# A change to a kernel

A Trainium2 kernel in Tile. Each change is traced through the code before it is run; then its result is given, and at the end why.

## The inputs

From the reference program:

~~~python
D_MODEL = 1024
BATCH = 1
SEQ = 1024
DEPTH = 1
D_MIX = D_MODEL
D_SSM = D_MIX // 2
D_ATTN = D_MIX // 2
SSM_GROUP_CH = 16
SSM_GROUPS = D_SSM // SSM_GROUP_CH
SSM_STATE = 64
HEAD_DIM = 64
N_HEADS = D_ATTN // HEAD_DIM
KV_HEADS = 2
Q_PER_KV = N_HEADS // KV_HEADS
WINDOW = 128
BLOCK = 128
D_PLE = 256
EPS = 1e-6
SPLIT_SIZES = (D_SSM, D_SSM, N_HEADS * HEAD_DIM, KV_HEADS * HEAD_DIM, KV_HEADS * HEAD_DIM, D_ATTN)
SPLIT_IDX = tuple(int(s) for s in np.cumsum(SPLIT_SIZES)[:-1])
D_IN = sum(SPLIT_SIZES)
kernel_name = "hymba_s5_swa_sink_alibi_layer"
_first_inputs = setup_inputs
_narrow_inputs = setup_inputs
~~~

The reference program's inputs, by name, type and shape:

~~~text
x: float32 [1, 1024, 1024]
p: float32 [1, 1, 1024, 256]
pre_norm_g: float32 [1, 1024]
w_in: float32 [1, 1024, 2304]
ssm_lam_re: float32 [1, 32, 64]
ssm_lam_im: float32 [1, 32, 64]
ssm_log_step: float32 [1, 32]
ssm_b_re: float32 [1, 32, 64, 16]
ssm_b_im: float32 [1, 32, 64, 16]
ssm_c_re: float32 [1, 32, 16, 64]
ssm_c_im: float32 [1, 32, 16, 64]
ssm_d: float32 [1, 512]
ssm_w_glu: float32 [1, 512, 512]
ssm_b_glu: float32 [1, 512]
attn_sinks: float32 [1, 8]
w_out: float32 [1, 1024, 1024]
post_norm_g: float32 [1, 1024]
pl_w_proj: float32 [1, 256, 1024]
pl_w_gate: float32 [1, 1024, 1024]
pl_b_gate: float32 [1, 1024]
~~~

## The kernel

This version passes the check below. Parts that the changes do not touch are left out, as marked.

~~~python
import math
from contextlib import ExitStack
from functools import partial
import numpy as np
import concourse.bass as bass
import concourse.tile as tile
from concourse import mybir
from concourse.masks import make_identity
F32 = mybir.dt.float32
F32R = mybir.dt.float32r
I32 = mybir.dt.int32
AF = mybir.ActivationFunctionType
ALU = mybir.AluOpType
AX = mybir.AxisListType
PSUM = bass.MemoryType.PSUM
DRAM = bass.MemoryType.DRAM
P = 128
D = 1024
T = 1024
KT = D // P
HALF = 512
G = 32
N = 64
PC = 16
CH = 8
NC = T // CH
EPS = 1e-6
HEADS = 8
NB = T // P
AHEAD = 20
BUFS = dict(t4=4, w_st=2, w_hi=4, w_lo=4, ta=2, mt=1, m=1, w=2, sw=2, qt=2, tz=2, co=2, si=2, u=2, e0=2, e1=1,
            coef=2, t7=2, stat=12, ps_mm=4, ps_tab=2, ps_w=1, ps_y=1)
MAGIC = 1.5 * 2.0**23
TWO_PI = 2.0 * math.pi
def _split_const(value, bits):
    m, e = math.frexp(value)
    return math.ldexp(math.floor(math.ldexp(m, bits)), e - bits)
PI_1 = _split_const(TWO_PI, 9)
PI_2 = _split_const(TWO_PI - PI_1, 11)
PI_3 = TWO_PI - PI_1 - PI_2
LN2_1 = _split_const(math.log(2.0), 11)
LN2_2 = math.log(2.0) - LN2_1
def layer_kernel(
    tc, x_in, xT, xS, pT, w_in, w_glu, w_out, w_gate, w_proj, vecs, sinks,
    lam_re, lam_im, log_step, bc, ssm_d, out,
):
    nc = tc.nc
    V, S, Q, PE = nc.vector, nc.scalar, nc.gpsimd, nc.tensor
    with ExitStack() as top:
        cp = top.enter_context(tc.tile_pool(name="const", bufs=1))
        mp = top.enter_context(tc.tile_pool(name="main", bufs=1))
        pp = top.enter_context(tc.tile_pool(name="psum", bufs=4, space=PSUM))
        dp = top.enter_context(tc.tile_pool(name="scratch", bufs=1, space=DRAM))
        w_in012 = [mp.tile([P, KT, P], F32, name="w_in012", tag="t4", bufs=BUFS["t4"]) for _ in range(3)]
        vec = cp.tile([P, 28], F32, name="vec")
        nc.scalar.dma_start(out=vec, in_=vecs)
        for i in range(3):
            nc.scalar.dma_start(out=w_in012[i][:, 0], in_=w_in[i][:, 0])
        ident = cp.tile([P, P], F32, name="ident")
        make_identity(nc, ident)
        g_pre, g_post = vec[:, 0:8], vec[:, 8:16]
        hb_gate = cp.tile([P, 8], F32, name="hb_gate")
        hb_glu = cp.tile([P, 4], F32, name="hb_glu")
        def t16(shape, dt, name):
            return mp.tile(shape, dt, name=name, tag="t16", bufs=7)
        def t4(shape, dt, name):
            return mp.tile(shape, dt, name=name, tag="t4", bufs=BUFS["t4"])
        def t2(shape, dt, name, tag):
            return mp.tile(shape, dt, name=name, tag=tag, bufs=BUFS[tag])
        def bank(tag, shape=(P, 512)):
            return pp.tile(list(shape), F32, name="ps_" + tag, tag=tag, bufs=BUFS["ps_" + tag])
        def split_to(hi, lo, t):
            S.activation(hi, t, AF.Copy)
            V.tensor_tensor(out=lo, in0=t, in1=hi.bitcast(F32), op=ALU.subtract)
        def load_part(hi, lo, src, ks, st=None):
            if st is None:
                st = t2([P, ks.stop - ks.start, P], F32, "w_st", "w_st")
            i = nc.sync.dma_start(out=st, in_=src[:, ks])
            split_to(hi, lo, st)
            return i
        w_last = []
        def load_split(src, kt):
            w = []
            for k in range(0, kt, 4):
                n = min(4, kt - k)
                hi = t2([P, n, P], F32R, "w_hi", "w_hi")
                lo = t2([P, n, P], F32R, "w_lo", "w_lo")
                w_last[:] = [load_part(hi, lo, src, slice(k, k + n))]
                w.append((hi, lo))
            return w
        def products(ps, w, act, ks, first=True, last=True):
            ah, al = act
            for n, (kw, ka) in enumerate(ks):
                wh, wl = (t[:, kw % 4, :] for t in w[kw // 4])
                f, l = first and n == 0, last and n == len(ks) - 1
                for h, o in enumerate(ps):
                    yield PE.matmul(o, lhsT=wh, rhs=ah(ka, h), start=f, stop=False)
                for h, o in enumerate(ps):
                    yield PE.matmul(o, lhsT=wh, rhs=al(ka, h), start=False, stop=False)
                for h, o in enumerate(ps):
                    yield PE.matmul(o, lhsT=wl, rhs=ah(ka, h), start=False, stop=l)
        def product(*args, **kw):
            for _ in products(*args, **kw):
                pass
        def by_half(tiles, n=4):
            return lambda k, h: tiles[k // n][:, k % n, h * HALF : (h + 1) * HALF]
        def over_partitions(sumsq, others):
            ps = bank("w")
            for t in range(8):
                PE.matmul(ps[:, t : t + 1], lhsT=sumsq[:, t * P : (t + 1) * P],
                          rhs=ones_col, start=True, stop=True)
                next(others, None)
            return ps[:, 0:8]
        def row_rstd(sums, name, between):
            v = cp.tile([P, 8], F32, name=name + "v")
            V.tensor_scalar(out=v, in0=sums, scalar1=1.0 / D, scalar2=EPS, op0=ALU.mult, op1=ALU.add)
            r = cp.tile([P, 8], F32, name=name + "r")
            V.tensor_scalar(out=r.bitcast(I32), in0=v.bitcast(I32), scalar1=-0.5, scalar2=float(0x5F3759DF), op0=ALU.mult, op1=ALU.add)
            V.tensor_scalar(out=v, in0=v, scalar1=-0.5, scalar2=None, op0=ALU.mult)
            e = cp.tile([P, 8], F32, name=name + "e")
            for _ in range(3):
                V.tensor_tensor(out=e, in0=r, in1=r, op=ALU.mult)
                V.tensor_tensor(out=e, in0=e, in1=v, op=ALU.mult)
                last = V.scalar_tensor_tensor(out=r, in0=e, scalar=1.5, in1=r, op0=ALU.add, op1=ALU.mult)
            if between:
                between(last)
            rb = t4([P, T], F32, name + "b")
            for h in range(2):
                pb = bank("yw"[h])
                for t in range(4):
                    PE.transpose(pb[:, t * P : (t + 1) * P],
                                 r[:, 4 * h + t : 4 * h + t + 1].broadcast_to([P, P]), ident)
                S.copy(out=rb[:, h * HALF : (h + 1) * HALF], in_=pb)
            return rb
        ones_col = cp.tile([P, 1], F32, name="ones_col")
        V.memset(ones_col, 1.0)
        S.activation(cp.tile([P, 1], F32, name="first"), ones_col, AF.Copy)
        V.tensor_scalar(out=hb_gate, in0=vec[:, 16:24], scalar1=0.5, scalar2=None, op0=ALU.mult)
        V.tensor_scalar(out=hb_glu, in0=vec[:, 24:28], scalar1=0.5, scalar2=None, op0=ALU.mult)
        x_hi = [t16([P, 4, T], F32R, f"x_hi{i}") for i in range(2)]
        x_lo = [t16([P, 4, T], F32R, f"x_lo{i}") for i in range(2)]
        xact = (by_half(x_hi), by_half(x_lo))
        x_st = t16([P, 4, T], F32, "x_st")
        x_sq = t16([P, 4, D], F32, "x_sq")
        sums = cp.tile([P, 8], F32, name="sums")
        def place(k):
            return (x_st if k < 4 else x_sq)[:, k % 4, :]
        def load_x(k, t=slice(0, T)):
            st, hi, lo = place(k)[:, t], x_hi[k // 4][:, k % 4, t], x_lo[k // 4][:, k % 4, t]
            i = nc.sync.dma_start(out=st, in_=xT[k * P : (k + 1) * P, t])
            S.activation(hi, st, AF.Copy, scale=g_pre[:, k : k + 1])
            V.scalar_tensor_tensor(out=lo, in0=st, scalar=g_pre[:, k : k + 1],
                                   in1=hi.bitcast(F32), op0=ALU.mult, op1=ALU.subtract)
            return i
        def square_x(t):
            sq = place(t)
            i = nc.sync.dma_start(out=sq, in_=x_in[t * P : (t + 1) * P, :])
            S.activation(sq, sq, AF.Square, accum_out=sums[:, t : t + 1])
            return i
        u_dr = [dp.tile([P, CH, NC], F32, name=f"u_dr{c}") for c in range(4)]
        y_dr = [dp.tile([P, CH, NC], F32, name=f"y_dr{c}") for c in range(4)]
        z_dr = [dp.tile([P, CH, NC], F32, name=f"z_dr{c}") for c in range(4)]
        def by_step(t):
            return t.rearrange("p (c j) -> p c j", j=CH)
        def evac_u(c, ps):
            u_sb = t4([P, CH, NC], F32, "u_sb")
            for h, o in enumerate(ps):
                V.tensor_tensor(
                    out=u_sb[:, :, h * 64 : (h + 1) * 64].rearrange("p j c -> p c j"),
                    in0=by_step(o), in1=by_step(rstd[:, h * HALF : (h + 1) * HALF]), op=ALU.mult)
            nc.sync.dma_start(out=u_dr[c], in_=u_sb)
        def psum_pair(tag="mm"):
            return [bank(tag) for _ in range(2)]
        warm = bank("y")
        for _ in range(21):
            PE.transpose(warm[:, 0:P], ident, ident)
        w012 = []
        for i in range(2):
            w012.append([(t2([P, 4, P], F32R, "w_hi", "w_hi"), t2([P, 4, P], F32R, "w_lo", "w_lo")) for _ in range(2)])
        w2 = t16([P, 2, KT, P], F32R, "w_2")
        w012.append([(w2[:, 0, 4 * i : 4 * i + 4], w2[:, 1, 4 * i : 4 * i + 4]) for i in range(2)])
        ps012 = [psum_pair(), psum_pair(), psum_pair("tab")]
        def load_w(i, a, b):
            hi, lo = (t[:, a % 4 : a % 4 + b - a] for t in w012[i][a // 4])
            st = w_in012[i][:, a:b]
            if a:
                nc.sync.dma_start(out=st, in_=w_in[i][:, a:b])
            split_to(hi, lo, st)
        with tc.manual_schedule(engines={mybir.EngineType.Activation, mybir.EngineType.DVE}):
            load_x(0, slice(0, HALF))
            load_w(0, 0, 1)
            load_w(1, 0, 1)
            load_w(2, 0, 1)
            load_x(0, slice(HALF, T))
            for i in range(3):
                load_w(i, 1, 4)
        for k in (1, 2, 3):
            early = load_x(k)
        for i in range(3):
            load_w(i, 4, KT)
        for k in range(4, KT):
            load_x(k)
        for t in range(8):
            loaded = square_x(t)
        def first_tiles(lo, hi):
            for h in range(2 if lo == 0 else 0):
                for i in range(3):
                    product([ps012[i][h]], w012[i], tuple(lambda k, _, f=f: f(k, h) for f in xact), [(0, 0)], last=False)
            for k in range(max(lo, 1), hi):
                for i in range(3):
                    product(ps012[i], w012[i], xact, [(k, k)], first=k == 0, last=k == KT - 1)
        chain, u_first = [], []
        with tc.manual_schedule(engines={mybir.EngineType.PE}):
            first_tiles(0, 4)
        def fourth_tile(ins):
            chain.append(ins)
            first_tiles(4, KT)
            with tc.high_priority():
                for ps in ps012:
                    u_sb = t4([P, CH, NC], F32, "u_sb")
                    for h, o in enumerate(ps):
                        S.copy(out=u_sb[:, :, h * 64 : (h + 1) * 64].rearrange("p j c -> p c j"), in_=by_step(o))
                    u_first.append(u_sb)
            w3.extend(load_split(w_in[3], KT))
            ps3.extend(psum_pair())
            product(ps3, w3, xact, [(k, k) for k in range(5)], last=False)
        w3, ps3 = [], []
        with tc.manual_schedule(engines={mybir.EngineType.PE}):
            with tc.high_priority():
                rstd = row_rstd(sums, "pre", fourth_tile)
            product(ps3, w3, xact, [(k, k) for k in range(5, KT)], first=False)
        with tc.high_priority():
            for c, u_sb in enumerate(u_first):
                V.tensor_tensor(out=u_sb, in0=u_sb, in1=rstd.rearrange("p (c j) -> p j c", j=CH), op=ALU.mult)
                nc.sync.dma_start(out=u_dr[c], in_=u_sb)
        def project(m):
            w = load_split(w_in[m], KT)
            ps = psum_pair()
            product(ps, w, xact, [(k, k) for k in range(KT)])
            return ps
        carved, carved_n = [], list(range(4))
        def small(shape, name):
            n = math.prod(shape[1:])
            if not carved or carved[1] + n > 512:
                carved[:] = [t2([P, 512], F32, "setup", ("co", "co", "si", "si")[carved_n.pop(0)]), 0]
            t = carved[0][:, carved[1] : carved[1] + n]
            carved[1] += n
            return t if len(shape) == 2 else t.rearrange("p (a b) -> p a b", b=shape[2])
        def kept(shape, name):
            return cp.tile(shape, F32, name=name)
        sgn = cp.tile([P, 1], F32, name="sgn")
        V.memset(sgn[0:64], -1.0)
        V.memset(sgn[64:128], 1.0)
        setup_loads = ExitStack()
        setup_loads.enter_context(tc.issue_after(early.ins))
        lam = small([P, 2, G], "lam")
        lst = small([P, G], "lst")
        for h in range(2):
            r = slice(64 * h, 64 * h + 64)
            nc.sync.dma_start(out=lam[r, 0, :], in_=lam_re)
            nc.sync.dma_start(out=lam[r, 1, :], in_=lam_im)
        nc.sync.dma_start(out=lst, in_=log_step.broadcast_to([P, G]))
        ddt = cp.tile([P, G], F32, name="ddt")
        nc.sync.dma_start(out=ddt, in_=ssm_d)
        setup_loads.close()
        def ts(o, i, s1, s2=None, op0=ALU.mult, op1=ALU.add):
            if s2 is None:
                V.tensor_scalar(out=o, in0=i, scalar1=s1, scalar2=None, op0=op0)
            else:
                V.tensor_scalar(out=o, in0=i, scalar1=s1, scalar2=s2, op0=op0, op1=op1)
        def tt(o, a, b, op):
            V.tensor_tensor(out=o, in0=a, in1=b, op=op)
        def stt(o, a, s, b, op0, op1):
            V.scalar_tensor_tensor(out=o, in0=a, scalar=s, in1=b, op0=op0, op1=op1)
        def exp_exact(x, n, name, minus_one=None):
            ts(x, x, -87.0, 88.0, ALU.max, ALU.min)
            t = small([P, n], name + "t")
            kf = small([P, n], name + "k")
            ts(t, x, 1.0 / math.log(2.0), MAGIC + 127.0)
            ts(kf, t, -(MAGIC + 127.0), None, ALU.add)
            V.tensor_scalar(out=t.bitcast(I32), in0=t.bitcast(I32), scalar1=23, scalar2=None,
                            op0=ALU.logical_shift_left)
            stt(x, kf, -LN2_1, x, ALU.mult, ALU.add)
            stt(x, kf, -LN2_2, x, ALU.mult, ALU.add)
            p = kf
            ts(p, x, 1.0 / 5040.0)
            for d in (720.0, 120.0, 24.0, 6.0, 2.0, 1.0):
                stt(p, p, 1.0 / d, x, ALU.add, ALU.mult)
            e = small([P, n], name + "e")
            stt(e, p, 1.0, t, ALU.add, ALU.mult)
            if minus_one is not None:
                tt(p, p, t, ALU.mult)
                stt(minus_one, t, -1.0, p, ALU.add, ALU.add)
            return e
        step = exp_exact(lst, G, "st")
        ab = small([P, 2, G], "ab")
        tt(ab, lam, step.unsqueeze(1).broadcast_to([P, 2, G]), ALU.mult)
        ea = small([P, 2, G], "ea")
        ts(ea[:, 0, :], ab[:, 0, :], 1.0)
        ts(ea[:, 1, :], ab[:, 0, :], float(CH))
        em1 = small([P, 2 * G], "em1")
        ee = exp_exact(ea.rearrange("p a g -> p (a g)"), 2 * G, "ex", em1)
        r8 = kept([P, G], "r8")
        V.tensor_copy(out=r8, in_=ee[:, G : 2 * G])
        NA = 8
        ang = small([P, NA, G], "ang")
        ts(ang[:, 0, :], ab[:, 1, :], 1.0)
        for j in range(NA - 1):
            ts(ang[:, 1 + j, :], ab[:, 1, :], float(CH * 2**j))
        rot = small([P, NA, G], "rot")
        ts(rot, ang, 1.0 / TWO_PI, MAGIC)
        ts(rot, rot, -MAGIC, None, ALU.add)
        for c in (PI_1, PI_2, PI_3):
            stt(ang, rot, -c, ang, ALU.mult, ALU.add)
        ts(ang, ang, -3.1415925, 3.1415925, ALU.max, ALU.min)
        sn = small([P, NA, G], "sn")
        S.activation(sn, ang, AF.Sin)
        cm = rot
        S.activation(cm, ang, AF.Sin, scale=0.5)
        tt(cm, cm, cm, ALU.mult)
        ts(cm, cm, -2.0)
        cs = small([P, NA, G], "cs")
        ts(cs, cm, 1.0, None, ALU.add)
        setup_rest = ExitStack()
        setup_rest.enter_context(tc.issue_after(chain[0].ins))
        L_re = kept([P, 9, G], "L_re")
        L_im = kept([P, 9, G], "L_im")
        V.memset(L_re[:, 0, :], 1.0)
        V.memset(L_im[:, 0, :], 0.0)
        tt(L_re[:, 1, :], ee[:, 0:G], cs[:, 0, :], ALU.mult)
        tt(L_im[:, 1, :], ee[:, 0:G], sn[:, 0, :], ALU.mult)
        f1 = small([P, G], "f1")
        f2 = small([P, G], "f2")
        co_re = small([P, G], "co_re")
        co_im = small([P, G], "co_im")
        num = small([P, G], "num")
        den = small([P, G], "den")
        tt(num, em1[:, 0:G], cs[:, 0, :], ALU.mult)
        tt(num, num, cm[:, 0, :], ALU.add)
        tt(den, lam[:, 0, :], lam[:, 0, :], ALU.mult)
        tt(f1, lam[:, 1, :], lam[:, 1, :], ALU.mult)
        tt(den, den, f1, ALU.add)
        V.reciprocal(out=den, in_=den)
        tt(f1, num, lam[:, 0, :], ALU.mult)
        tt(f2, L_im[:, 1, :], lam[:, 1, :], ALU.mult)
        tt(co_re, f1, f2, ALU.add)
        tt(co_re, co_re, den, ALU.mult)
        tt(f1, L_im[:, 1, :], lam[:, 0, :], ALU.mult)
        tt(f2, num, lam[:, 1, :], ALU.mult)
        tt(co_im, f1, f2, ALU.subtract)
        tt(co_im, co_im, den, ALU.mult)
        def cmul(o_re, o_im, a_re, a_im, b_re_, b_im_, shape, name):
            n = math.prod(shape[1:])
            def temp(tag):
                return t2([P, n], F32, name, tag).rearrange("p (a b) -> p a b", b=shape[2])
            t1, t2_, t3, t4_ = (temp(t) for t in ("qt", "qt", "w", "w"))
            tt(t1, a_re, b_re_, ALU.mult)
            tt(t2_, a_im, b_im_, ALU.mult)
            tt(t3, a_re, b_im_, ALU.mult)
            tt(t4_, a_im, b_re_, ALU.mult)
            tt(o_re, t1, t2_, ALU.subtract)
            tt(o_im, t3, t4_, ALU.add)
        def powers(lo, n, by):
            def b(t):
                return t[:, by : by + 1, :].broadcast_to([P, n, G])
            cmul(L_re[:, by + lo : by + lo + n, :], L_im[:, by + lo : by + lo + n, :],
                 L_re[:, lo : lo + n, :], L_im[:, lo : lo + n, :], b(L_re), b(L_im), [P, n, G], f"L{by}")
        powers(1, 1, 1)
        powers(1, 2, 2)
        powers(1, 4, 4)
        LB_re_, LB_im_ = (kept([P, G, CH], n) for n in ("LB_re", "LB_im"))
        LB_re, LB_im = (t.rearrange("p g k -> p k g") for t in (LB_re_, LB_im_))
        ts(LB_re[:, CH - 1, :], co_re, 1.0)
        ts(LB_im[:, CH - 1, :], co_im, 1.0)
        for n in (1, 2, 4):
            a, b = slice(CH - n, CH), slice(CH - 2 * n, CH - n)
            cmul(LB_re[:, b, :], LB_im[:, b, :], LB_re[:, a, :], LB_im[:, a, :],
                 L_re[:, n : n + 1, :].broadcast_to([P, n, G]), L_im[:, n : n + 1, :].broadcast_to([P, n, G]), [P, n, G], f"LB{n}")
        V.tensor_scalar(out=LB_re_, in0=LB_re_, scalar1=sgn[:, 0:1], scalar2=-1.0, op0=ALU.mult, op1=ALU.mult)
        ts(L_im, L_im, sgn[:, 0:1])
        setup_rest.close()
        nsn = sn
        ts(nsn, sn, sgn[:, 0:1])
        e0 = [t2([P, G, 16], F32, "e0", "e0") for _ in range(2)]
        e1 = t2([P, 2, G, 8], F32, "e1", "e1")
        e1 = [e1[:, 0], e1[:, 1]]
        for e, base, levels in ((e0, 1, 4), (e1, 5, 3)):
            Q.memset(e[0][:, :, 0:1], 1.0)
            Q.memset(e[1][:, :, 0:1], 0.0)
            V.tensor_copy(out=e[0][:, :, 1], in_=cs[:, base, :])
            V.tensor_copy(out=e[1][:, :, 1], in_=nsn[:, base, :])
            for l in range(1, levels):
                n = 2**l
                w_re = cs[:, base + l, :].unsqueeze(2).broadcast_to([P, G, n])
                w_im = nsn[:, base + l, :].unsqueeze(2).broadcast_to([P, G, n])
                cmul(e[0][:, :, n : 2 * n], e[1][:, :, n : 2 * n], e[0][:, :, 0:n], e[1][:, :, 0:n],
                     w_re, w_im, [P, G, n], f"e{base}_{l}")
        GB = 4
        WID = GB * NC
        def big(name, tag):
            return t2([P, WID], F32, name, tag)
        t7_dr = dp.tile([G // GB, GB, PC, 2 * CH, PC], F32, name="t7_dr")
        zero = t2([GB * PC, CH * PC], F32, "zero", "u")
        Q.memset(zero, 0.0)
        with tc.issue_after(loaded.ins):
            nc.sync.dma_start(out=t7_dr[:, :, :, 0:CH, :].rearrange("c g q k n -> (g q) c (k n)"),
                                in_=zero.unsqueeze(1).broadcast_to([GB * PC, G // GB, CH * PC]))
        last = cp.tile([P, PC], F32, name="last")
# ... lines 409 to 411 left out
        def of_in(L, c):
            return L[:, c * GB : c * GB + GB, :].unsqueeze(2).broadcast_to([P, GB, PC, CH])
        def of_out(L, c):
            return L[:, 1 : 1 + CH, c * GB : c * GB + GB].rearrange("p k g -> p g k").unsqueeze(3).broadcast_to([P, GB, CH, PC])
        def view_in(t):
            return t.rearrange("p (g q k) -> p g q k", k=CH, q=PC)
        def view_out(t):
            return t.rearrange("p (g k q) -> p g k q", k=CH, q=PC)
        def ev(t):
            return t.rearrange("p (g a b) -> p g a b", a=8, b=16)
        def per_in(b, n):
            return b["coef"][:, :, n, :].unsqueeze(3).broadcast_to([P, GB, PC, CH])
        def per_out(b, n):
            return b["coef"][:, :, n, :].unsqueeze(2).broadcast_to([P, GB, CH, PC])
        def inputs(b):
            c = b["c"]
            gs = slice(c * GB, (c + 1) * GB)
            U = b["U"] = t2([P, GB, NC], F32, "U", "u")
            nc.sync.dma_start(out=U, in_=u_dr[c // 2][(c % 2) * 64 : (c % 2) * 64 + 64].rearrange("(g q) j c -> (q j) g c", q=PC))
            coef = b["coef"] = t2([P, GB, 4, PC], F32, "coef", "coef")
            with tc.issue_after(loaded.ins):
                nc.sync.dma_start(out=coef, in_=bc[:, gs])
            t1, mt = big("t1", "ta"), big("mt", "mt")
            b["mt"] = mt
# ... lines 436 to 443 left out
        def into_states(b):
            c, U, coef, m, mt = (b[n] for n in ("c", "U", "coef", "m", "mt"))
            gs = slice(c * GB, (c + 1) * GB)
            w = b["w"] = big("w", "w")
            ps = bank("w")
# ... lines 449 to 463 left out
            for g in range(GB):
                nc.sync.dma_start(out=bass.AP(tensor=t7_dr.tensor, offset=o + g * PC * n + n - PC, ap=[[n, PC], [-PC, CH], [1, PC]]), in_=t7[:, g, :])
            for g in range(GB):
                nc.sync.dma_start(out=tz[:, g * P : (g + 1) * P],
                                  in_=bass.AP(tensor=t7_dr.tensor, offset=o + g * PC * n + CH * PC, ap=[[n, PC], [-PC, CH], [1, P]]))
            a, qt = big("t2", "ta"), big("qt", "qt")
# ... lines 470 to 473 left out
        def phases(b):
            gs = slice(b["c"] * GB, (b["c"] + 1) * GB)
            co, si = b["co"], b["si"] = big("co", "co"), big("si", "si")
            def a_(t):
                return t[:, gs, :].unsqueeze(3).broadcast_to([P, GB, 8, 16])
            def b_(t):
                return t[:, gs, :].unsqueeze(2).broadcast_to([P, GB, 8, 16])
# ... lines 481 to 488 left out
        swaps = []
        def swapped(src, queue):
            dst = big("sw", "sw")
            queue.dma_start(out=dst[0:64], in_=src[64:128])
            swaps.append(queue.dma_start(out=dst[64:128], in_=src[0:64]))
            return dst
        def scan(b):
            w, w2, co, si, c = (b[n] for n in ("w", "w2", "co", "si", "c"))
            tt(w, w, co, ALU.mult)
            tt(w2, w2, si, ALU.mult)
            tt(w, w, w2, ALU.add)
            s = b["s"] = big("s", "w")
            for g in range(GB):
                V.tensor_tensor_scan(out=s[:, g * NC : (g + 1) * NC],
                                     data0=r8[:, c * GB + g : c * GB + g + 1].broadcast_to([P, NC]),
                                     data1=w[:, g * NC : (g + 1) * NC], initial=0.0, op0=ALU.mult, op1=ALU.add)
            b["s2"] = swapped(s, nc.sync)
        def outputs(b, behind):
            s, s2, co, si, c, U, tz, qt = (b[n] for n in ("s", "s2", "co", "si", "c", "U", "tz", "qt"))
# ... lines 508 to 521 left out
            for g in range(GB):
                r = (c % 2) * 64 + g * PC
                b["stored"] = nc.sync.dma_start(out=y_dr[c // 2][r : r + PC].rearrange("q i c -> i q c"), in_=y[:, g, :])
        def scaled(ps, t, scale=1.0):
            for h, o in enumerate(ps):
                hs = slice(h * HALF, (h + 1) * HALF)
                V.scalar_tensor_tensor(out=t[:, hs], in0=o, scalar=scale, in1=rstd[:, hs], op0=ALU.mult, op1=ALU.mult)
            return t
        def project_k():
            t = scaled(project(8), t4([P, T], F32, "k_f"))
            for kv in range(2):
                rows = slice(64 * kv, 64 * kv + 64)
                split_to(kk_hi[rows, kv, :], kk_lo[rows, kv, :], t[rows])
        def copy_k(kv, part):
            rows, other = slice(64 * kv, 64 * kv + 64), slice(64 - 64 * kv, 128 - 64 * kv)
            nc.sync.dma_start(out=part[other, kv, :].bitcast(F32), in_=part[rows, kv, :].bitcast(F32))
        def project_v():
            vt = scaled(project(9), t4([P, T], F32, "v_f"))
            for half in range(2):
                ps = bank("tab")
                for b in range(4):
                    PE.transpose(ps[:, b * P : (b + 1) * P], vt[:, (4 * half + b) * P : (4 * half + b + 1) * P], ident)
                S.copy(out=v_f[:, half * HALF : (half + 1) * HALF], in_=ps)
            V.tensor_tensor(out=v_step[:, P:T], in0=v_f[:, P:T], in1=v_f[:, 0 : T - P], op=ALU.subtract)
        def project_q(m):
            ps = project(14 + m)
            for h, o in enumerate(ps):
                hs = slice(h * HALF, (h + 1) * HALF)
                V.tensor_tensor(out=q_f[:, m, hs], in0=o, in1=rstd[:, hs], op=ALU.mult)
        def project_z_attn(m):
            t = scaled(project(10 + m), t4([P, T], F32, "z_half"), 0.5)
            z = z_att[:, m, :]
            S.activation(z, t, AF.Tanh)
            V.scalar_tensor_tensor(out=z, in0=z, scalar=1.0, in1=t, op0=ALU.add, op1=ALU.mult)
        def project_z_ssm(m):
            t = t4([P, CH, NC], F32, "z_half")
            for h, o in enumerate(project(4 + m)):
                hs = slice(h * HALF, (h + 1) * HALF)
                V.scalar_tensor_tensor(out=t[:, :, h * 64 : (h + 1) * 64].rearrange("p i c -> p c i"),
                                       in0=o.rearrange("p (c i) -> p c i", i=CH), scalar=0.5,
                                       in1=rstd[:, hs].rearrange("p (c i) -> p c i", i=CH), op0=ALU.mult, op1=ALU.mult)
            z = t4([P, CH, NC], F32, "z_tanh")
            S.activation(z, t, AF.Tanh)
            V.scalar_tensor_tensor(out=z, in0=z, scalar=1.0, in1=t, op0=ALU.add, op1=ALU.mult)
            nc.sync.dma_start(out=z_dr[m], in_=z)
        kk = t16([P, 2, 2, T], F32R, "kk")
        kk_hi, kk_lo = kk[:, 0], kk[:, 1]
        v_f = cp.tile([P, T], F32, name="v_f")
        v_step = cp.tile([P, T], F32, name="v_step")
# ... lines 571 to 582 left out
        for c, b in enumerate(batch):
            with tc.high_priority(offset=AHEAD):
                following = batch[c + 1] if c + 1 < len(batch) else None
                if following:
                    inputs(following)
# ... lines 588 to 597 left out
        own = cp.tile([P, P], I32, name="own")
# ... lines 599 to 603 left out
        V.copy_predicated(out=dist, mask=own, data=near)
        bias = [t2([P, 4, P], F32, "bias", "e0") for _ in range(2)]
        for h in range(HEADS):
            V.tensor_scalar(out=bias[h // 4][:, h % 4, :], in0=dist, scalar1=-8.0 * 2.0 ** (-(h + 1)), scalar2=None, op0=ALU.mult)
        sink = cp.tile([P, HEADS], F32, name="sink")
        nc.sync.dma_start(out=sink, in_=sinks.broadcast_to([P, HEADS]))
        V.tensor_scalar(out=sink, in0=sink, scalar1=-1.0, scalar2=None, op0=ALU.mult)
        own_t = cp.tile([P, P], F32, name="own_t")
        Q.memset(own_t, 1.0)
        Q.affine_select(out=own_t, in_=own_t, compare_op=ALU.is_ge, fill=0.0, base=0, pattern=[[1, P]], channel_multiplier=-1)
        def queries(b):
            qs = slice(b * P, (b + 1) * P)
            hi = t2([P, 4, P], F32R, "bq_hi", ("mt", "tz")[b % 2])
            lo = t2([P, 4, P], F32R, "bq_lo", ("m", "sw")[b % 2])
            split_to(hi, lo, q_f[:, :, qs])
            st = [t2([P, 4, P], F32R, "bq", t) for t in ("u", "si")]
            for kv in range(2):
                rows, other = slice(64 * kv, 64 * kv + 64), slice(64 - 64 * kv, 128 - 64 * kv)
                nc.gpsimd.dma_start(out=st[kv][rows].bitcast(F32), in_=hi[rows].bitcast(F32))
                nc.gpsimd.dma_start(out=st[kv][other].bitcast(F32), in_=lo[rows].bitcast(F32))
            return st
        def stat(name):
            return t2([P, 4], F32, name, "stat")
        class Unit:
            def __init__(self, i):
                self.b, self.half = divmod(i, 2)
                self.qs = slice(self.b * P, (self.b + 1) * P)
                self.ms = slice(2 * self.half, 2 * self.half + 2)
            def scores(self):
                b = self.b
# ... lines 634 to 661 left out
            def exponents(self):
                self.sm = stat("sm")
                for m in range(4):
                    S.activation(self.sc[:, m, :], self.sc[:, m, :], AF.Exp, bias=self.mx[:, m : m + 1], scale=-1.0,
                                 accum_out=self.sm[:, m : m + 1])
            def normalized(self):
                sc, sm = self.sc, self.sm
                V.reciprocal(out=sm, in_=sm)
                for m in range(4):
                    if self.half:
                        S.activation(sc[:, m, 0:P], sc[:, m, 0:P], AF.Copy, scale=sm[:, m : m + 1])
                    else:
                        V.tensor_scalar(out=sc[:, m, 0:P], in0=sc[:, m, 0:P], scalar1=sm[:, m : m + 1], scalar2=None, op0=ALU.mult)
            def transposed(self):
                pt = self.pt = bank("wy"[self.half])
                for m in range(4):
                    PE.transpose(pt[:, m * P : (m + 1) * P], self.sc[:, m, 0:P], ident)
                self.p = t2([P, 4, P], F32, "p", "ta")
                self.moved = S.copy(out=self.p, in_=pt.rearrange("p (m q) -> p m q", m=4))
            def parted(self):
                if self.b:
                    self.own = t2([P, 4, P], F32, "p_own", "qt")
                    V.tensor_tensor(out=self.own, in0=self.pt.rearrange("p (m q) -> p m q", m=4),
                                    in1=own_t.unsqueeze(1).broadcast_to([P, 4, P]), op=ALU.mult)
            def values(self):
                pv = self.pv = bank("wy"[self.half], (P, 2, P))
                parts = [(v_f, self.b - 1, self.p), (v_step, self.b, self.own)] if self.b else [(v_f, 0, self.p)]
                for n, (v, kb, p) in enumerate(parts):
                    for kv in range(2):
                        cols = slice(kb * P + 64 * kv, kb * P + 64 * kv + 64)
                        PE.matmul(pv[64 * kv : 64 * kv + 64], lhsT=v[:, cols], rhs=p[:, 2 * kv : 2 * kv + 2, :],
                                  start=n == 0, stop=n == len(parts) - 1)
            def gated(self):
                V.tensor_tensor(out=q_f[:, self.ms, self.qs], in0=self.pv, in1=z_att[:, self.ms, self.qs], op=ALU.mult)
        HC = CH // 2
        pieces = {}
        def at(n, f, *args):
            pieces.setdefault(n, []).append(partial(f, *args))
        ssm_end = batch[-1]
        def behind(i):
            return tc.issue_after(i.ins) if i else ExitStack()
        class SsmGate:
            def __init__(self, m, n):
                self.m = m
                at(n - 3, self.load)
                for k in range(KT):
                    at(n + k, self.multiply, k)
                for i, f in enumerate((self.scale, self.tanh, self.store)):
                    at(n + KT + i, f)
            def load(self):
                self.w = load_split(w_in[4 + self.m], KT)
            def multiply(self, k):
                if k == 0:
                    self.ps = psum_pair()
                product(self.ps, self.w, xact, [(k, k)], first=k == 0, last=k == KT - 1)
            def scale(self):
                t = self.t = t4([P, CH, NC], F32, "z_half")
                for h, o in enumerate(self.ps):
                    hs = slice(h * HALF, (h + 1) * HALF)
                    V.scalar_tensor_tensor(out=t[:, :, h * 64 : (h + 1) * 64].rearrange("p i c -> p c i"),
                                           in0=o.rearrange("p (c i) -> p c i", i=CH), scalar=0.5,
                                           in1=rstd[:, hs].rearrange("p (c i) -> p c i", i=CH), op0=ALU.mult, op1=ALU.mult)
            def tanh(self):
                self.z = t4([P, CH, NC], F32, "z_tanh")
                with behind(self.m == 3 and ssm_end["gelu"]):
                    S.activation(self.z, self.t, AF.Tanh)
            def store(self):
                V.scalar_tensor_tensor(out=self.z, in0=self.z, scalar=1.0, in1=self.t, op0=ALU.add, op1=ALU.mult)
                with behind(self.m == 3 and ssm_end["stored"]):
                    nc.sync.dma_start(out=z_dr[self.m], in_=self.z)
        class Glu:
            def __init__(self, hf, m, n):
                self.hf, self.m = hf, m
                at(n - 3, self.load)
                at(n - 1, self.load_gates)
                for k in range(2):
                    at(n + k, self.multiply, k)
                for i, f in enumerate((self.tanh, self.gate, self.split)):
                    at(n + 2 + i, f)
            def load(self):
                self.w = t2([P, 4, P], F32, "w_glu", "w_hi")
                with behind((self.hf, self.m) > (0, 1) and glu_in["last"]):
                    nc.sync.dma_start(out=self.w, in_=w_glu[self.m])
            def load_gates(self):
                self.zt = t4([P, 2, HALF], F32, "z_th")
                with behind(glu_in["last"]):
                    nc.sync.dma_start(out=self.zt[:, 0].rearrange("p (i c) -> p i c", i=HC), in_=z_dr[self.m][:, HC * self.hf : HC * self.hf + HC, :])
            def multiply(self, n):
                if n == 0:
                    self.ps = bank("mm")
                for k in (2 * n, 2 * n + 1):
                    PE.matmul(self.ps, lhsT=self.w[:, k, :], rhs=glu_in["y"][:, self.hf, k, :], start=k == 0, stop=k == 3)
            def tanh(self):
                S.activation(self.zt[:, 1], self.ps, AF.Tanh, bias=hb_glu[:, self.m : self.m + 1], scale=0.5)
            def gate(self):
                z, th = self.zt[:, 0], self.zt[:, 1]
                V.scalar_tensor_tensor(out=th, in0=th, scalar=1.0, in1=glu_in["y"][:, self.hf, self.m, :], op0=ALU.add, op1=ALU.mult)
                V.scalar_tensor_tensor(out=th, in0=th, scalar=0.5, in1=z, op0=ALU.mult, op1=ALU.mult)
            def split(self):
                hs = slice(self.hf * HALF, (self.hf + 1) * HALF)
                split_to(glu_out[0][:, self.m, hs], glu_out[1][:, self.m, hs], self.zt[:, 1])
        glu_in, glu_out = {}, []
        def load_y():
            y = glu_in["y"] = t16([P, 2, 4, HALF], F32, "y_all")
            for c, hf in [(c, hf) for c in range(4) for hf in range(2)]:
                with behind(swaps[-1]):
                    glu_in["last"] = nc.sync.dma_start(out=y[:, hf, c, :].rearrange("p (i c) -> p i c", i=HC), in_=y_dr[c][:, HC * hf : HC * hf + HC, :])
        n = 0
        for m in range(2, 4):
# ... lines 771 to 773 left out
        for hf in range(2):
            if hf == 0:
                at(n, lambda: glu_out.extend(t16([P, 4, T], F32R, f"m_{i}") for i in ("hi", "lo")))
            for m in range(4):
                Glu(hf, m, n)
                n += 2
        mixed = [None] * 2
        class OutHalf:
            def __init__(self, m, ns):
                self.m = m
                at(ns[0] - 3, self.load)
                for k, n in enumerate(ns):
                    at(n, self.multiply, k)
                at(ns[-1] + 1, self.store)
            def load(self):
                self.w = load_split(w_out[self.m][:, 0:4], 4)
            def multiply(self, k):
                if k == 0:
                    self.ps = psum_pair()
                product(self.ps, self.w, (by_half([glu_out[0]]), by_half([glu_out[1]])), [(k, k)], first=k == 0, last=k == 3)
            def store(self):
                if self.m % 4 == 0:
                    mixed[self.m // 4] = t16([P, 4, T], F32, "mixed")
                for h, o in enumerate(self.ps):
                    S.copy(out=mixed[self.m // 4][:, self.m % 4, h * HALF : (h + 1) * HALF], in_=o)
        for m in range(KT):
            OutHalf(m, [n, n + 1, n + 2, n + 6 + m] if m < 2 else range(n, n + 4))
            n += (3, 5)[m] if m < 2 else 4
        def run_pieces(lo, hi):
            for n in range(lo, hi):
                for f in pieces.get(n, ()):
                    f()
# ... lines 806 to 825 left out
        FIRST = 3
        def per_layer(m):
            if m < FIRST:
                w = load_split(w_proj[m], 2)
            else:
                w = [tuple(wp[:, n, m - FIRST] for n in range(2))]
            ps = psum_pair("tab" if m % 3 == 1 else "mm")
            yield from products(ps, w, (by_half([pt[:, 0]]), by_half([pt[:, 1]])), [(0, 0), (1, 1)])
            for o in ps:
                t = t2([P, HALF], F32, "pls", ("si", "u", "e0", "co", "tz", "qt", "w", "sw")[m])
                S.copy(out=t, in_=o)
                pls.append(t)
        pt = t16([P, 2, 2, T], F32R, "pt")
        for k in range(2):
            t = t4([P, T], F32, "p_st")
            nc.sync.dma_start(out=t, in_=pT[k * P : (k + 1) * P, :])
            split_to(pt[:, 0, k, :], pt[:, 1, k, :], t)
        for m in range(FIRST):
            for _ in per_layer(m):
# ... lines 845 to 849 left out
        for b in range(NB):
            qs = slice(b * P, (b + 1) * P)
            split_to(a_hi[:, :, qs], a_lo[:, :, qs], q_f[:, :, qs])
        wp = t16([P, 2, KT - FIRST, 2, P], F32R, "wp")
        for a, b in ((FIRST, 6), (6, KT)):
            st = t4([P, b - a, 2, P], F32, "wp_st")
            nc.sync.dma_start(out=st, in_=w_proj[a:b].rearrange("m p k n -> p m k n"))
            split_to(wp[:, 0, a - FIRST : b - FIRST], wp[:, 1, a - FIRST : b - FIRST], st)
        last_unit.close()
        sumsq = t4([P, T], F32, "sumsq2")
        aact = (by_half([a_hi]), by_half([a_lo]))
        for m in range(KT):
# ... lines 862 to 865 left out
            for h, o in enumerate(ps):
                hs = slice(h * HALF, (h + 1) * HALF)
                def half(t):
                    return t.rearrange("p (j c) -> p j c", j=CH)[:, :, 64 * h : 64 * h + 64]
# ... lines 870 to 878 left out
        for i in range(2):
            load_part(*w2[i], w_gate[2], slice(4 * i, 4 * i + 4))
        w_first = [load_split(w_gate[m], KT) for m in range(2)] + [w2]
        h_hi, h_lo = zip(*[[t16([P, 4, T], F32R, f"h_{n}{i}") for n in ("hi", "lo")] for i in range(2)])
        hact = (by_half(h_hi), by_half(h_lo))
        lows = []
        def make_h(k):
            x2 = t4([P, T], F32, "x2")
            nc.sync.dma_start(out=x2, in_=xS[k * P : (k + 1) * P, :])
            for t in [slice(0, HALF), slice(HALF, T)] if k == 0 else [slice(0, T)]:
                hk = mixed[k // 4][:, k % 4, t]
                with ExitStack() as after:
# ... lines 891 to 893 left out
                sum2 = V.tensor_tensor(out=hk, in0=hk, in1=x2[:, t], op=ALU.add)
                hi, lo = h_hi[k // 4][:, k % 4, t], h_lo[k // 4][:, k % 4, t]
                S.activation(hi, hk, AF.Copy)
                low = V.tensor_tensor(out=lo, in0=hk, in1=hi.bitcast(F32), op=ALU.subtract)
            lows.append(low)
            return sum2
        def finish(m, o, h, a=0, n=HALF):
            hs = slice(h * HALF + a, h * HALF + a + n)
            t = t2([P, HALF], F32, "o_t", "ta")[:, 0:n]
            S.activation(t, o, AF.Tanh, bias=hb_gate[:, m : m + 1], scale=0.5)
            V.scalar_tensor_tensor(out=t, in0=t, scalar=1.0, in1=pls[2 * m + h][:, a : a + n], op0=ALU.add, op1=ALU.mult)
            V.scalar_tensor_tensor(out=t, in0=t, scalar=0.5, in1=mixed[m // 4][:, m % 4, hs], op0=ALU.mult, op1=ALU.add)
            nc.sync.dma_start(out=out[m * P : (m + 1) * P, hs], in_=t)
        with tc.manual_schedule(engines={mybir.EngineType.PE}):
            others = (s for m in range(FIRST, KT) for s in per_layer(m))
            def some(n):
                for _ in range(n):
                    next(others)
# ... lines 912 to 929 left out
        for m in range(3, KT):
            w = load_split(w_gate[m], KT)
            ps = psum_pair("tab" if m % 3 == 2 else "mm")
            if m < KT - 1:
# ... lines 934 to 936 left out
                continue
            for h, a, n in ((0, 0, HALF), (1, 0, HALF // 2), (1, HALF // 2, HALF // 2)):
                o = ps[h] if a == 0 else bank("tab")
                piece = tuple(lambda k, _, f=f: f(k, h)[:, a : a + n] for f in hact)
# ... lines 941 to 943 left out
def _blocks(w, kt):
    k, m = w.shape
    return np.ascontiguousarray(w.reshape(kt, P, m // P, P).transpose(2, 1, 0, 3))
def _pairs(a, axis):
    a = np.moveaxis(a, axis, 0)
    a = a.reshape((2, 4, 64) + a.shape[1:]).swapaxes(0, 1).reshape(a.shape)
    return np.moveaxis(a, 0, axis)
def kernel(x, p, pre_norm_g, w_in, ssm_lam_re, ssm_lam_im, ssm_log_step, ssm_b_re, ssm_b_im,
# ... lines 952 to 955 left out
    def c(a):
        return np.ascontiguousarray(a)
    x, p, w_in = np.asarray(x), np.asarray(p), np.asarray(w_in)[0]
    u, zs, q, k, v, za = np.split(w_in, [512, 1024, 1536, 1664, 1792], axis=1)
    w_in = np.concatenate([u, zs, k, v, _pairs(za, 1), _pairs(q, 1)], axis=1)
    wo = np.asarray(w_out)[0]
    wo = np.concatenate([wo[:512], _pairs(wo[512:], 0)], axis=0)
    def steps(a):
        return c(a.reshape(-1, NC, CH).transpose(0, 2, 1).reshape(-1, T))
    def cols(a):
        return np.asarray(a)[0].reshape(-1, P).T
    b_re, b_im = (np.asarray(a)[0].transpose(1, 0, 2) for a in (ssm_b_re, ssm_b_im))
    c_re, c_im = (np.asarray(a)[0].transpose(2, 0, 1) for a in (ssm_c_re, ssm_c_im))
    ins = {
        "x": c(x[0]), "xT": c(x[0].T), "xS": steps(x[0].T), "pT": steps(p[0, 0].T),
        "w_in": _blocks(w_in, 8), "w_glu": _blocks(np.asarray(ssm_w_glu)[0], 4),
        "w_out": _blocks(wo, 8), "w_gate": _blocks(np.asarray(pl_w_gate)[0], 8),
        "w_proj": _blocks(np.asarray(pl_w_proj)[0], 2),
        "vecs": c(np.concatenate([cols(pre_norm_g), cols(post_norm_g), cols(pl_b_gate), cols(ssm_b_glu)], axis=1)),
        "sinks": c(np.asarray(attn_sinks)),
        "lam_re": c(np.asarray(ssm_lam_re)[0].T), "lam_im": c(np.asarray(ssm_lam_im)[0].T),
# ... lines 977 to 981 left out
    args = [nc.dram_tensor("in_" + n, a.shape, mybir.dt.from_np(a.dtype), kind="ExternalInput").ap() for n, a in ins.items()]
    out = nc.dram_tensor("out_T", (D, T), F32, kind="ExternalOutput").ap()
# ... lines 984 to 988 left out
~~~

## The check

Each version is built for the chip and then run in the instruction-level simulator with its race detector on. The run must end, and the outputs must be finite and agree with the reference within bounds. A version can fail by a data race, a semaphore race, a deadlock, NaN or inf, wrong values, a read of memory that it has not written, or a refusal by the build. The simulator fills memory that was never written with NaN and refuses most reads of bytes that still belong to an earlier tile. Tile gives a tile its slot at its first write; tiles of one tag take their slots in the order in which the code first writes them, while other ready work may be reordered; a deadlock over slots is found when the kernel is built.

## Change 1, to the kernel above

~~~diff
--- before.py
+++ after.py
@@ -53,9 +53,6 @@
         dp = top.enter_context(tc.tile_pool(name="scratch", bufs=1, space=DRAM))
         w_in012 = [mp.tile([P, KT, P], F32, name="w_in012", tag="t4", bufs=BUFS["t4"]) for _ in range(3)]
         vec = cp.tile([P, 28], F32, name="vec")
-        nc.scalar.dma_start(out=vec, in_=vecs)
-        for i in range(3):
-            nc.scalar.dma_start(out=w_in012[i][:, 0], in_=w_in[i][:, 0])
         ident = cp.tile([P, P], F32, name="ident")
         make_identity(nc, ident)
         g_pre, g_post = vec[:, 0:8], vec[:, 8:16]
@@ -145,12 +142,16 @@
         sums = cp.tile([P, 8], F32, name="sums")
         def place(k):
             return (x_st if k < 4 else x_sq)[:, k % 4, :]
-        def load_x(k, t=slice(0, T)):
+        def bring_x(k, t, queue):
+            return queue.dma_start(out=place(k)[:, t], in_=xT[k * P : (k + 1) * P, t])
+        def split_x(k, t=slice(0, T)):
             st, hi, lo = place(k)[:, t], x_hi[k // 4][:, k % 4, t], x_lo[k // 4][:, k % 4, t]
-            i = nc.sync.dma_start(out=st, in_=xT[k * P : (k + 1) * P, t])
             S.activation(hi, st, AF.Copy, scale=g_pre[:, k : k + 1])
             V.scalar_tensor_tensor(out=lo, in0=st, scalar=g_pre[:, k : k + 1],
                                    in1=hi.bitcast(F32), op0=ALU.mult, op1=ALU.subtract)
+        def load_x(k):
+            i = bring_x(k, slice(0, T), nc.sync)
+            split_x(k)
             return i
         def square_x(t):
             sq = place(t)
@@ -180,24 +181,35 @@
         w2 = t16([P, 2, KT, P], F32R, "w_2")
         w012.append([(w2[:, 0, 4 * i : 4 * i + 4], w2[:, 1, 4 * i : 4 * i + 4]) for i in range(2)])
         ps012 = [psum_pair(), psum_pair(), psum_pair("tab")]
-        def load_w(i, a, b):
+        def bring_w(a, b):
+            for i in range(3):
+                nc.sync.dma_start(out=w_in012[i][:, a:b], in_=w_in[i][:, a:b])
+        def split_w(i, a, b):
             hi, lo = (t[:, a % 4 : a % 4 + b - a] for t in w012[i][a // 4])
-            st = w_in012[i][:, a:b]
-            if a:
-                nc.sync.dma_start(out=st, in_=w_in[i][:, a:b])
-            split_to(hi, lo, st)
+            split_to(hi, lo, w_in012[i][:, a:b])
+        halves = [slice(0, HALF), slice(HALF, T)]
+        bring_x(0, halves[0], nc.sync)
+        nc.sync.dma_start(out=vec, in_=vecs)
+        bring_w(0, 1)
+        bring_x(0, halves[1], nc.scalar)
+        bring_w(1, 2)
+        bring_x(1, slice(0, T), nc.sync)
+        bring_w(2, 4)
         with tc.manual_schedule(engines={mybir.EngineType.Activation, mybir.EngineType.DVE}):
-            load_x(0, slice(0, HALF))
-            load_w(0, 0, 1)
-            load_w(1, 0, 1)
-            load_w(2, 0, 1)
-            load_x(0, slice(HALF, T))
+            split_x(0, halves[0])
             for i in range(3):
-                load_w(i, 1, 4)
-        for k in (1, 2, 3):
+                split_w(i, 0, 1)
+            split_x(0, halves[1])
+            for i in range(3):
+                split_w(i, 1, 2)
+            split_x(1)
+            for i in range(3):
+                split_w(i, 2, 4)
+        for k in (2, 3):
             early = load_x(k)
+        bring_w(4, KT)
         for i in range(3):
-            load_w(i, 4, KT)
+            split_w(i, 4, KT)
         for k in range(4, KT):
             load_x(k)
         for t in range(8):
~~~

### Trace

1. The diff, hunk by hunk.
   - Hunk 1 removes the early loads of `vec` and of `w_in012[i][:, 0]` on the scalar queue. Both tiles stay declared: `vec` in pool `const`, `w_in012` under tag `t4` (4 slots).
   - Hunk 2 splits `load_x` into `bring_x` (DMA into `place(k)`) and `split_x` (ScalarE hi, VectorE lo, both scaled by `g_pre`). The new `load_x(k)` takes whole rows only.
   - Hunk 3 replaces `load_w` by `bring_w` (three DMAs) and `split_w` (hi and lo). It places the `vec` load after `bring_x(0, halves[0], nc.sync)`, puts one x half on the scalar queue, and cuts the weights as 0:1, 1:2, 2:4, 4:8. No shape, PSUM bank or tag count changes.

2. Weight ranges. For `split_w(i, 0, 1)`, `a // 4` is 0 and the slice is 0:1. For (1, 2) it is 1:2, and for (2, 4) it is 2:4, all in the first pair. For (4, 8), `a // 4` is 1 and the slice is 0:4. Columns 0 to 7 are each written once in hi and lo. `bring_w` over the same four ranges fills `w_in012[i]` columns 0 to 7 for i = 0, 1, 2. Each `bring_w(a, b)` is written before the `split_w` of that range, so every split reads landed bytes under Tile's dependency. This closes.

3. x ranges. `bring_x(0, halves[0])`, `bring_x(0, halves[1])` and `bring_x(1, slice(0, T))` come before `split_x(0, halves[0])`, `split_x(0, halves[1])` and `split_x(1)`. Then `load_x` runs for 2 and 3, and later for 4 to 7. Thus k = 0 to 7 are each brought once and split once. `place(3)` is `x_st[:, 3]` and `place(4)` is `x_sq[:, 0]`. `early` was the DMA of k = 3 and still is, so `issue_after(early.ins)` has its instruction. The overwrites of `x_st` and `x_sq` by `square_x` come later in the code than the splits that read them, as `for t in range(8)` follows all of them.

4. Slots. Does the new order of first writes wedge a tag? `t16` has 7 slots, and the tiles alive here are `x_hi` (2), `x_lo` (2), `x_st`, `x_sq` and `w_2`, which makes 7. Each gets a free slot in any order. `t4` holds three `w_in012` tiles of its four slots until their last split. `w_hi` and `w_lo` have 4 slots each, and `w012[0]` and `w012[1]` take two pairs each, that is 4. Nobody waits for a release among these, so no cycle arises from the reorder.

5. Operand legality. `nc.scalar.dma_start` and `nc.sync.dma_start` are plain f32 copies between DRAM and SBUF of equal shapes: `place(k)[:, t]` is 128 by 512 or 128 by 1024, and so is the slice of `xT`. The Trainium skill's "DMA: Bandwidth & Descriptors" assigns plain transfers to the SP and ACT queues, so `bring_x(0, halves[1], nc.scalar)` is legal. No cast is involved, since `w_in012` is `F32` and `F32R` is written only by `S.activation` and the VectorE subtract.

6. PE consumers. `first_tiles(0, 4)` reads x tile 0 by halves with `(0, 0)`, then k = 1, 2, 3 with the weights of column k. It is written after the whole load block, so every hi and lo that it reads has an earlier writer. The `warm` transposes read `ident` only, written by `make_identity`. Nothing is missing there.

7. Now the readers of `vec`, since its load moved. `g_pre` is `vec[:, 0:8]`, first read in `split_x(0, halves[0])`, which follows `nc.sync.dma_start(out=vec, in_=vecs)`. That reader is covered. Are there others in the stretch between the old place of the load and the new one?

   Just after `ones_col` the untouched code has `V.tensor_scalar(out=hb_gate, in0=vec[:, 16:24], scalar1=0.5, ...)` and `V.tensor_scalar(out=hb_glu, in0=vec[:, 24:28], ...)`. These stand before `x_hi = [t16(...)]`, hence before hunk 2, while the only write to `vec` now stands in hunk 3, after `ps012` is built.

8. Could something else order the read behind the DMA? `hb_gate` and `hb_glu` are direct statements, not functions that run later. `make_identity` writes `ident` and not `vec`. Tile derives dependencies from the access history in the order of the code, so at these two reads the history of `vec` has no writer. No RAW edge exists. When the DMA is traced afterwards, it becomes a write after a read, and it must wait until the two VectorE instructions have read. The order is therefore fixed the wrong way round: columns 16 to 27 are read before they are ever loaded, on every schedule.

   In the earlier version the load stood immediately after the declaration of `vec`, which is why the same two lines were sound.

9. What the wrong read gives. `vec` comes from pool `const` and takes its slot at its first write, which is the DMA. The two reads before it touch 12 columns, 48 bytes per partition, of a tile that no instruction has written. That is a read of unwritten memory. If it were let through, the bytes would be the NaN fill; `hb_gate` would be NaN and enters `S.activation(t, o, AF.Tanh, bias=hb_gate[:, m : m + 1], scale=0.5)` in `finish`, with `hb_glu` likewise in `Glu.tanh`. The output would then be NaN. The read itself is met first, near the start of the kernel.

10. Other removals. The removed scalar DMAs for `w_in012[i][:, 0]` are replaced by `bring_w(0, 1)`, and no reader of those columns stands earlier than it: the first is `split_w(i, 0, 1)`. `g_post`, at `vec[:, 8:16]`, has no printed reader before the load. Only the two bias lines are left uncovered.

11. Weighing. The new ranges, slots, queues and PE order close. The single fault is certain: `hb_gate` and `hb_glu` are computed from `vec` before the one DMA that fills it, and the dependency tracking holds that DMA behind them. The forecast is a read of memory that was never written. NaN in the output is the consequence if that read is not stopped, and a refusal by the builder for reading a tile without a slot is a lesser possibility.

Verdict before the run: it reads memory that it has not written, or goes out of bounds (chance of passing: 3 in 100).

### Result

The version read memory that it had not written, or went out of bounds.

~~~text
RuntimeError: Attempt to read data for sbuf tensor vec_69 (id: 9) accessed memory that's uninitialized
~~~

## Trying a fix

Steps 7 to 9 found this fault: `vec_69` (id 9) is `vec`, read by the `hb_gate` and `hb_glu` lines before its only load, which the change moved below them. The repair moves both reads behind that load and keeps the new queue order.

~~~diff
--- before.py
+++ after.py
@@ -133,6 +133,4 @@
         V.memset(ones_col, 1.0)
         S.activation(cp.tile([P, 1], F32, name="first"), ones_col, AF.Copy)
-        V.tensor_scalar(out=hb_gate, in0=vec[:, 16:24], scalar1=0.5, scalar2=None, op0=ALU.mult)
-        V.tensor_scalar(out=hb_glu, in0=vec[:, 24:28], scalar1=0.5, scalar2=None, op0=ALU.mult)
         x_hi = [t16([P, 4, T], F32R, f"x_hi{i}") for i in range(2)]
         x_lo = [t16([P, 4, T], F32R, f"x_lo{i}") for i in range(2)]
@@ -215,4 +213,6 @@
         for t in range(8):
             loaded = square_x(t)
+        V.tensor_scalar(out=hb_gate, in0=vec[:, 16:24], scalar1=0.5, scalar2=None, op0=ALU.mult)
+        V.tensor_scalar(out=hb_glu, in0=vec[:, 24:28], scalar1=0.5, scalar2=None, op0=ALU.mult)
         def first_tiles(lo, hi):
             for h in range(2 if lo == 0 else 0):
~~~

Both bias lines now follow the load of `vec`, so each takes a dependency on it, and their readers `finish` and `Glu.tanh` come much later. No tile, slot or bank is added. The remaining risk is a fault that the early stop hid, such as a deadlock or race from the rearranged loads. The printed ranges and the seven `t16` tiles close, so a pass is likely. Chance of passing: 90 in 100.

The patched version passed the check.

The pass confirms that both bias lines, placed behind the load of `vec`, close the fault, and that the rearranged loads hid no second one that the check finds; the patched version was not run on a chip. This cures the fault, with no order beyond the two needed dependencies. It gives up no line of the change. The code shows no other early reader of `vec` to mend.

## Why change 1 failed

The deciding rule is that a read depends on a write only when the write stands before it in the code. It comes from Tile's tracking of accesses. Before the change the load directly after the declaration protected these lines. A chip would be harmed: both biases would be computed from leftover SBUF bytes and feed the `Tanh` activations.

The trace in hindsight. Steps 7 and 8 decided it, and step 9's count holds: 8 + 4 columns, 12 × 4 = 48 bytes per partition. The result settles step 11's open alternative, "a refusal by the builder for reading a tile without a slot": the build went through and the read itself was stopped. Step 4's slot counts (2 + 2 + 1 + 1 + 1 = 7 for `t16`; 2 × 2 = 4 for `w_hi` and for `w_lo`) agree with the code, and the patched version passed with the same load order.

To carry over. When a change moves a tile's only load later in the code, search every line between the old place and the new one for reads of that tile, including lines outside the diff, since Tile gives a read no dependency on a write that comes after it.
